# A change to a kernel

A Trainium2 kernel in Tile. Each change is traced through the code before it is run; then its result is given, and at the end why.

## The inputs

From the reference program:

~~~python
D_MODEL = 1024
BATCH = 1
SEQ = 256
DEPTH = 4
N_MIXERS = 3
HEAD_DIM = 64
ROT_DIM = HEAD_DIM // 4
ROPE_THETA = 500000.0
NORM_EPS = 1e-6
D_FF = 4 * D_MODEL
DIFF_HEADS = D_MODEL // (2 * HEAD_DIM)
DIFF_QK_WIDTH = DIFF_HEADS * 2 * HEAD_DIM
DIFF_V_DIM = 2 * HEAD_DIM
DIFF_IN = 2 * DIFF_QK_WIDTH + DIFF_HEADS * DIFF_V_DIM
DENSE_Q_BLOCK = 128
MOBA_HEADS = D_MODEL // HEAD_DIM
MOBA_BLOCK = 256
MOBA_TOPK = 3
MOBA_Q_CHUNK = 32
MOBA_IN = 3 * MOBA_HEADS * HEAD_DIM
SWA_HEADS = D_MODEL // HEAD_DIM
SWA_KV_HEADS = SWA_HEADS // 8
SWA_WINDOW = 128
SWA_Q_BLOCK = SWA_WINDOW
SWA_IN = (SWA_HEADS + 2 * SWA_KV_HEADS) * HEAD_DIM
N_DIFF = (DEPTH + 2) // 3
N_MOBA = (DEPTH + 1) // 3
N_SWA = DEPTH // 3
kernel_name = "hybrid_diff_moba_swa_sink_trunk"
_drawn_inputs = setup_inputs
def setup_inputs(seed: int = 0) -> dict:
    key = jax.random.key(seed)
    ks = jax.random.split(key, 24)
    f32 = jnp.float32
    nrm = lambda k, shape, scale: jax.random.normal(k, shape, f32) * scale
    x = jax.random.normal(ks[0], (BATCH, SEQ, D_MODEL), f32)
    positions = jnp.broadcast_to(jnp.arange(SEQ, dtype=jnp.int32)[None, :], (BATCH, SEQ))
    return {
        "x": x,
        "positions": positions,
        "attn_norm_g": 1.0 + nrm(ks[1], (DEPTH, D_MODEL), 0.02),
        "mlp_norm_g": 1.0 + nrm(ks[2], (DEPTH, D_MODEL), 0.02),
        "diff_w_in": nrm(ks[3], (N_DIFF, D_MODEL, DIFF_IN), D_MODEL ** -0.5),
        "diff_w_out": nrm(ks[4], (N_DIFF, DIFF_HEADS * DIFF_V_DIM, D_MODEL), (DIFF_HEADS * DIFF_V_DIM) ** -0.5),
        "diff_lam_q1": nrm(ks[5], (N_DIFF, HEAD_DIM), 0.1),
        "diff_lam_k1": nrm(ks[6], (N_DIFF, HEAD_DIM), 0.1),
        "diff_lam_q2": nrm(ks[7], (N_DIFF, HEAD_DIM), 0.1),
        "diff_lam_k2": nrm(ks[8], (N_DIFF, HEAD_DIM), 0.1),
        "diff_subln_g": 1.0 + nrm(ks[9], (N_DIFF, DIFF_V_DIM), 0.02),
        "moba_w_in": nrm(ks[10], (N_MOBA, D_MODEL, MOBA_IN), D_MODEL ** -0.5),
        "moba_w_out": nrm(ks[11], (N_MOBA, MOBA_HEADS * HEAD_DIM, D_MODEL), (MOBA_HEADS * HEAD_DIM) ** -0.5),
        "swa_w_in": nrm(ks[12], (N_SWA, D_MODEL, SWA_IN), D_MODEL ** -0.5),
        "swa_b_in": nrm(ks[13], (N_SWA, SWA_IN), 0.02),
        "swa_sinks": nrm(ks[14], (N_SWA, SWA_HEADS), 0.5),
        "swa_w_out": nrm(ks[15], (N_SWA, SWA_HEADS * HEAD_DIM, D_MODEL), (SWA_HEADS * HEAD_DIM) ** -0.5),
        "mlp_w_up": nrm(ks[16], (DEPTH, D_MODEL, D_FF), D_MODEL ** -0.5),
        "mlp_w_down": nrm(ks[17], (DEPTH, D_FF, D_MODEL), 0.5 * D_FF ** -0.5),
        "final_norm_g": 1.0 + nrm(ks[18], (D_MODEL,), 0.02),
    }
def setup_inputs(seed=0):
    import zlib
    import numpy as np
    out = dict(_drawn_inputs(seed))
    spreads = {}
    factors = {'mlp_norm_g': 3.19,
     'diff_subln_g': 3.591,
     'swa_b_in': 24.706,
     'swa_sinks': 20.581,
     'final_norm_g': 8.299}
    for name, (base, spread) in spreads.items():
        noise = np.random.default_rng([zlib.crc32(name.encode()), seed]).standard_normal(out[name].shape)
        drawn = base * np.exp(spread * noise) if base else spread * noise
        out[name] = __import__('jax').numpy.asarray(drawn.astype(out[name].dtype))
    for name, factor in factors.items():
        out[name] = (out[name] * factor).astype(out[name].dtype)
    return out
~~~

## The kernel

This version passes the check below. Parts that the changes do not touch are left out, as marked.

~~~python
import math
from contextlib import ExitStack
import numpy as np
import concourse.bass as bass
import concourse.tile as tile
from concourse import bass_isa, mybir
from concourse._compat import with_exitstack
from concourse.masks import make_identity
F32 = mybir.dt.float32
F32R = mybir.dt.float32r
I32 = mybir.dt.int32
AF = mybir.ActivationFunctionType
OP = mybir.AluOpType
AX = mybir.AxisListType
P = 128
D = 1024
S = 256
NT = S // P
DEPTH = 4
FF = 4096
HD = 64
# ... lines 22 to 25 left out
RAW = 4
SPLIT = 3
# ... lines 28 to 40 left out
def f(ap):
    return ap.bitcast(F32)
class Task:
    def __init__(self, engine, cost, do, after, lag, rank, take, order, name):
        self.lag, self.rank, self.order, self.name, self.ways = lag, rank, order, name, {engine: (cost, do)}
        self.after, self.take, self.gives, self.done = [x for x in after if x is not None], take or {}, [], 0.0
def after(x, engine):
    return x.lag if x.engine != engine else OWN if engine in ("DVE", "ACT") else 0.0
class Plan:
    def __init__(self, room):
        self.tasks, self.room, self.now, self.named = [], room, None, 0
    def add(self, engine, cost, do, after=(), lag=None, rank=1, take=None, named=True):
        lag = {"PE": 0.2, "POOL": 0.08}.get(engine, 0.13) if lag is None else lag
        t = Task(engine, cost, do, after, lag, rank, take, len(self.tasks), self.named if named else None)
        self.tasks.append(t)
        self.named += named
        return t
    def give(self, name, tasks, holder, i=0):
        back = [name, holder, i, len(tasks)]
        for t in tasks:
            t.gives.append(back)
    def forth(self, key):
        tokens = {k: [(0.0, x) for x in ids] for k, ids in self.room.items()}
        waits, ready, free, given = [len(t.after) for t in self.tasks], {}, {}, {}
        self.progress = 0.0
        def open_(t):
            t.from_ = {e: max([0.0] + [x.end + after(x, e) for x in t.after]) for e in t.ways}
            t.main = next(iter(t.ways))
            for engine in t.ways:
                ready.setdefault(engine, []).append(t)
# ... lines 71 to 117 left out
    def back(self, last):
        waits, ready, free, held = [len(t.before) for t in self.tasks], {}, {}, [0.0] * len(self.tasks)
# ... lines 120 to 151 left out
        last, found = self.forth(self.first_key), []
# ... lines 153 to 159 left out
        for self.now in sorted(self.tasks, key=lambda t: t.start):
            self.now.ways[self.now.engine][1]()
class Ordered:
    def __init__(self, tc, engine):
        self.tc, self.engine = tc, engine
# ... lines 165 to 170 left out
def trunk(ctx: ExitStack, tc: tile.TileContext, xT, gains, lams, swa_row, fng, weights, out):
    nc = tc.nc
    V, A, G, T = (Ordered(tc, x) for x in (nc.vector, nc.scalar, nc.gpsimd, nc.tensor))
    cst = ctx.enter_context(tc.tile_pool(name="cst", bufs=1))
    tiny = ctx.enter_context(tc.tile_pool(name="tiny", bufs=2))
    sb = ctx.enter_context(tc.tile_pool(name="sb", bufs=2))
    ps = ctx.enter_context(tc.tile_pool(name="ps", bufs=4, space=bass.MemoryType.PSUM))
    def bank(name, i=0):
        j = plan.now.got["wk"][i] if plan.now else 0
        return ps.tile([P, 512], F32, tag=f"wk{j}", name=name, bufs=1)
    def two_banks(name):
        return ps.tile([P, 2, 512], F32, tag="acc", name=name, bufs=2)
    def room(j, shape, name, dt=F32):
        return sb.tile(shape, dt, tag=f"slot{j}", name=name, bufs=1)
    def r3(n):
        return lambda t: t.rearrange("p (a b) -> p a b", a=n)
    plan = Plan({"wk": range(4), "acc": range(2), "raw": range(RAW), "w": range(SPLIT), "e": (4, 5),
                 "et": (6, 7, 12, 13), "q": (2, 3), "o": range(2), "ns": range(2), "sq": range(2)})
    add, give = plan.add, plan.give
    def act(n, do, after=(), more=0.0, **kw):
        return add("ACT", 0.105 + 0.00083 * n + more, do, after, **kw)
    def dve(n, do, after=(), more=0.0, **kw):
        return add("DVE", 0.072 + 0.00104 * n + more, do, after, **kw)
    PSUM, SCALED, SUMMED = -0.04, 0.09, 0.19
    def either(costs, to_act, to_dve, after=(), **kw):
# ... lines 196 to 199 left out
        A.activation(o, x, AF.Copy, scale=scale)
    def on_dve(o, x, scale):
        V.tensor_scalar(o, x, scale, None, op0=OP.mult)
    def pe(cost, do, after=(), rank=1, **kw):
        return add("PE", cost, do, after, rank=rank, **kw)
    main = [None, 0.0]
    def product(cost, do, after, take=None, named=True):
        main[0] = t = pe(cost, do, [*after, main[0]], 2, take=take, named=named)
        main[1] += cost
        t.done = main[1]
        return t
    def matmul(o, lhsT, rhs, start, stop):
        T.matmul(o, lhsT, rhs, start=start, stop=stop, skip_group_check=True)
    def transpose(o, x):
        T.transpose(o, x, ident)
    def mm3(o, lh, ll, rh, rl, start, stop):
        matmul(o, lh, rh, start, False)
# ... lines 217 to 245 stand in the diff
            s = slice(*self.cuts[h:h + 2])
            V.tensor_tensor(self.tiles["wlo"][:, s], self.tiles["raw"][:, s], f(self.tiles["whi"][:, s]), op=OP.subtract)
        def at(self, w, n, k):
            return r3(n)(self.tiles[("whi", "wlo")[w]])[:, k]
# ... lines 250 to 255 stand in the diff
        return pieces[-1]
    def release(x):
        give("w", [main[0]], x.hi[0])
    hT = [cst.tile([P, 512], F32, name=f"hT{j}") for j in range(4)]
    xv = xT.rearrange("(b p) t -> p b t", p=P)
    gn = cst.tile([P, 2 * DEPTH * 8 + 2 + NT], F32, name="gn")
    gv = gn[:, :2 * DEPTH * 8].rearrange("p (k l b) -> p k l b", k=2, l=DEPTH)
    sg = gn[:, 2 * DEPTH * 8:2 * DEPTH * 8 + 2]
    posi = gn[:, 2 * DEPTH * 8 + 2:].bitcast(I32)
    h_ready = [None] * 8
    def load_x(after):
        d = sum(x is not None for x in h_ready)
# ... lines 268 to 305 left out
    def rotary_tables():
        last = [add("GIVEN", 3.3, lambda: None, lag=0.0)]
        def tiny_op(do, more=0.05):
            last[:] = [dve(0, do, last, more, rank=4)]
        def small(do, more=0.0):
# ... lines 311 to 314 left out
        lo = cst.tile([P, NT, 8], F32, name="an_lo")
# ... lines 316 to 318 left out
        part = cst.tile([P, NT, 8], F32, name="turns_part")
        for turn, bits in ((2.0 ** 16 * math.pi, 10), (2.0 * math.pi, 9), (2.0 * math.pi, 20)):
            E, step = (G, small) if bits == 10 else (V, tiny_op)
            def less(x, c, E=E, step=step):
                if E is V:
                    step(lambda: V.scalar_tensor_tensor(x, q, -c, x, op0=OP.mult, op1=OP.add))
                else:
                    step(lambda: G.tensor_scalar(part, q, -c, None, op0=OP.mult))
                    step(lambda: G.tensor_tensor(x, x, part, op=OP.add))
# ... lines 328 to 344 left out
        tiny_op(lambda: V.scalar_tensor_tensor(ab, an, -1.0, an, op0=OP.mult, op1=OP.max))
        tiny_op(lambda: V.tensor_scalar(ab, ab, -1.0, math.pi / 2, op0=OP.mult, op1=OP.add))
        def sines():
            A.activation(sn, an, AF.Sin)
            A.activation(cc[:, :, 0:8], ab, AF.Sin)
        last[:] = [add("ACT", 1.6, sines, last, rank=4)]
        tiny_op(lambda: V.tensor_copy(cc[:, :, 8:16], cc[:, :, 0:8]))
        tiny_op(lambda: V.tensor_scalar(nsn, sn, -1.0, None, op0=OP.mult))
        return last[0]
    def lambdas(after):
        lam_init = [0.8 - 0.6 * math.exp(-0.3 * i) for i in (0, 3)]
        st = {}
        def load():
# ... lines 358 to 364 stand in the diff
        def last():
            V.tensor_tensor(nlam, st["ls"][:, 1], st["ls"][:, 0], op=OP.subtract)
            for s in range(2):
                V.tensor_scalar(nlam[:, s:s + 1], nlam[:, s:s + 1], -lam_init[s], None, op0=OP.add)
                V.tensor_scalar(sg[:, s:s + 1], sg[:, s:s + 1], 1.0 - lam_init[s], None, op0=OP.mult)
        a = add("DMA", 0.8, load, [after], lag=6.5)
        a = dve(512, first, [a], 0.2, rank=4)
        a = act(4, lambda: A.activation(st["ls"], st["ls"], AF.Exp), [a], 1.2, rank=4)
        return dve(0, last, [a], 0.4, rank=4)
    def rsqrt(y, x, n):
        t = tiny.tile([P, n], F32, tag="nw", name="nw", bufs=6)
        V.tensor_scalar(y.bitcast(I32), x.bitcast(I32), -0.5, 1597463007.0, op0=OP.mult, op1=OP.add)
        for _ in range(3):
            V.tensor_tensor(t, y, y, op=OP.mult)
# ... lines 379 to 381 left out
    class Normed:
        def __init__(self, gain):
            self.gain, self.both, self.acc = gain, [None] * 4, None
            self.x, self.r = (cst.tile([P, NT], F32, name=f"{x}{next(norms)}") for x in ("nx", "nr"))
            self.hi, self.lo, self.last = [None] * 8, [None] * 8, None
        def part(self, d, after, on_vector=False):
            j, b = d // 2, d % 2
            def high():
                if self.both[j] is None:
                    self.both[j] = sb.tile([P, 2, 2, S], F32R, tag=f"hg{j}", name=f"hg{j}", bufs=1)
                A.activation(self.both[j][:, b, 0], hT[j][:, S * b:S * b + S], AF.Copy, scale=self.gain[:, d:d + 1])
# ... lines 393 to 403 left out
        def sum(self, j, after, rank=1):
            st = {}
            def square():
                if j == 0:
                    self.acc = sb.tile([P, 512], F32, tag="acc2", name="acc2", bufs=1)
# ... lines 409 to 421 left out
        def row(self, rank=1):
            def do():
                self.s = sb.tile([P, S], F32, tag="rows", name="rows", bufs=1)
                G.partition_all_reduce(self.s, self.acc[:, :S], P, bass_isa.ReduceOp.add)
            held = add("DVE", 0.84, lambda: None, [self.last], lag=-0.84, rank=rank)
            return add("POOL", 1.95, do, [self.last, held], rank=rank)
        def column(self, rank=1):
            x = self.x
            def do():
                s = self.s.rearrange("p (t m) -> p t m", t=NT)
                V.tensor_tensor(s, s, ident[:, None, :].to_broadcast([P, NT, P]), op=OP.mult)
                V.tensor_reduce(x, s, axis=AX.X, op=OP.add)
                V.tensor_scalar(x, x, 1.0 / D, EPS, op0=OP.mult, op1=OP.add)
            return x, dve(512, do, [self.row(rank)], 0.48, rank=rank)
        def column_by_products(self):
            x = self.x
            st = {}
            def do():
                st["p"] = bank("p_sum")
                for t in range(NT):
                    matmul(st["p"][:, P * t:P * t + P], self.acc[:, P * t:P * t + P], ones, True, True)
            def done():
# ... lines 444 to 449 left out
        def factor(self, by_products):
# ... lines 451 to 454 left out
    PRODUCTS = ((0, 0), (1, 0), (0, 1))
    STEPS = (0.2267, 0.12)
    def proj(n, width):
        st, last = {}, []
# ... lines 459 to 465 left out
    def projected(n, w, st, ks, width=512, order=PRODUCTS):
        per, done = 2048 // width, []
        for at, (t, k, a, b) in enumerate((t, k, a, b) for k in ks for a, b in order for t in range(NT)):
            def do(t=t, k=k, a=a, b=b):
                if not st:
                    st["p"] = two_banks("p_in")
                matmul(st["p"][:, t, :width], n.both[k // 2][:, k % 2, a, P * t:P * t + P], w.at(b, per, k % per),
                       k + a + b == 0, k == 7 and (a, b) == order[-1])
# ... lines 474 to 476 left out
    def first_two(n):
        made, st, done, order = [], ({}, {}), ([], []), PRODUCTS[::2] + PRODUCTS[1:2]
        def load(y, h, parts, last):
            return add("DMA", 3.4 / parts, lambda: made[y].load(h, parts), last, lag=2.0, take={"raw": 1} if h == 0 else None)
        loads, last = [[] for _ in range(4)], []
# ... lines 482 to 487 left out
        for h in range(4):
            last = [load_x(last)]
            last = [load(2, h, 4, last)]
            loads[2] += last
        for h in range(2):
            last = [load(3, h, 2, last)]
            loads[3] += last
        for y in range(4):
            made.append(piece(parts=len(loads[y]), loads=loads[y], **{"cuts": (0, 512, 1024, 1536, 2048)} if y < 3 else {}))
        for k in range(4):
            for y in range(2):
                done[y].extend(projected(n, made[y], st[y], [k], order=order))
                if k == 3:
                    release(made[y])
        for y in range(2):
            done[y].extend(projected(n, made[2 + y], st[y], range(4, 8), order=order))
# ... lines 504 to 511 stand in the diff
        V.tensor_tensor(tb[:, :, :, 8:16], x[:, :, :, 0:8],
                        sn[:, :, None, :].to_broadcast([P, NT, nsub, 8]), op=OP.mult)
        V.tensor_tensor(x[:, :, :, 0:16], ta, tb, op=OP.add)
    def roped(x, nsub, after):
        return dve(96 * nsub, lambda: rope(x[0].rearrange("p t (s e) -> p t s e", e=HD), nsub), after, 0.34)
    COLS = (slice(1, 1 + P), slice(1 + P, 1 + 3 * P))
    def scores(q, k, both, mask, sinks, sums_of, after, begin=None):
        st = {}
        def products():
            st["p"] = [bank("p_s0"), bank("p_s1", 1)]
            (qh, ql), (kh, kl) = q(), k()
            for t, n in ((1, S), (0, P)):
                o = st["p"][t][:, :2 * n].rearrange("p (h m) -> p h m", h=2)
                a = slice(P * t, P * t + P)
# ... lines 526 to 531 left out
        first = pe(0.85 if both else 1.07, products, after, take={"wk": 2, "e": 1})
# ... lines 533 to 561 left out
        st = {}
        def do():
            st["p"] = bank("p_t")
            for j in range(3):
                transpose(st["p"][:, P * j:P * j + P], e()[:, 1 + P * j:1 + P * j + P])
# ... lines 567 to 571 left out
    class Keys:
        def __init__(self, both, after):
# ... lines 574 to 587 left out
        st = {}
        def do():
            st["p"] = bank("p_qk")
            for b in range(n):
                for t in range(NT):
                    transpose(st["p"][:, S * b + P * t:S * b + P * t + P], src(b, t))
        a = pe(0.225 * n, do, after, take={"wk": 1})
        return (lambda: st["p"][:, :S * n].rearrange("p (b m) -> p b m", m=S)), a
    class Queries:
        def __init__(self, both, src, after):
            p, a = turn(src, 2, after)
            def high():
                j = plan.now.got["q"][0]
                self.high = sb.tile([P, 2, S], F32R, tag=f"u{j - 2}", name="qh", bufs=1)
                self.both = room(j, [P, 2, 2, S], "qhl", F32R)
                A.activation(self.high, p(), AF.Copy, scale=0.125)
# ... lines 604 to 619 left out
        def high():
            for h, s in enumerate(HALVES):
                A.activation(keys.tiles[0][s, :n, h, :], p()[s], AF.Copy)
# ... lines 623 to 629 left out
        hi = add("ACT", 0.36 + 0.0017 * S * n, high, [a])
        lo = dve(2 * S * n, low, [hi], 0.3)
# ... lines 632 to 634 left out
        def __init__(self, slot):
            self.slot, self.parts, self.l0, self.et, self.ready, self.turn = slot, [None] * 8, {}, {}, {}, {}
# ... lines 637 to 673 left out
                ss = st["ss"] = tiny.tile([P, 2 * NT], F32, tag="ss", name="ss")
# ... lines 675 to 681 left out
                V.scalar_tensor_tensor(st["ss"], st["ss"], 1.0 / P, el, op0=OP.mult, op1=OP.add)
# ... lines 683 to 694 left out
            def high():
                st["both"] = room(14 + g, [P, 2, 2, S], "oo", F32R)
                A.activation(st["both"][:, :, 0], r3(2)(st["q"]), AF.Copy, scale=gain)
            def low():
                V.scalar_tensor_tensor(st["both"][:, :, 1], r3(2)(st["q"]), gain, f(st["both"][:, :, 0]),
                                       op0=OP.mult, op1=OP.subtract)
# ... lines 701 to 716 left out
        def __init__(self, mask, sinks):
            self.parts, self.mask, self.sinks, self.et, self.ready, self.turn = [None] * 8, mask, sinks, {}, {}, {}
# ... lines 719 to 761 left out
            def high():
                st["both"] = room(14 + g, [P, 2, 2, S], "oo", F32R)
                A.activation(st["both"][:, :, 0], r3(2)(st["p"]), AF.Copy)
            def low():
                V.tensor_tensor(st["both"][:, :, 1], r3(2)(st["p"]), f(st["both"][:, :, 0]), op=OP.subtract)
# ... lines 767 to 784 left out
        for at, c in enumerate((0, 1, "v", 2, 3, "v")):
# ... lines 786 to 822 left out
    def windowed(n, r, keys):
        st = {}
        def load():
# ... lines 826 to 829 left out
        loaded = add("DMA", 2.0, load, [main[0]], lag=2.0)
        negated = dve(0, lambda: V.tensor_scalar(st["rest"][:, 272:288], st["rest"][:, 256:272], -1.0, None, op0=OP.mult),
                      [loaded])
        class Sinks:
            def __init__(self, b):
                self.b = b
# ... lines 836 to 839 left out
        for c, (width, other, pairs) in enumerate(((512, S, (0,)), (256, 0, (1,)), (512, 0, (2, 3)))):
            p, last, begin = proj(n, width)
            got, tile = [], [lambda: room(0, [P, NT, 512], "vkq"), lambda: sb.tile([P, NT, S], F32, tag="o", name="qn"),
# ... lines 843 to 870 left out
    def joined(o, p, after):
        st = {}
        def cross():
            st["c"] = r3(2)(sb.tile([P, 512], F32, tag="cross", name="cross"))
            A.activation(st["c"], p()[..., S:], AF.Copy)
        a = act(512, cross, after, PSUM, rank=-1)
        return dve(512, lambda: V.tensor_tensor(o(), p()[..., :S], st["c"], op=OP.add), [a], 0.1, rank=-1)
    def out_proj(parts, n):
        banks, adds, begins = {}, [], []
        for g in range(4):
# ... lines 881 to 884 left out
            for a, d in order:
                def do(a=a, d=d, w=w, g=g):
                    if d // 4 not in banks:
                        banks[d // 4] = two_banks(f"p_d{d // 4}")
                    c, x = slice(P * d, P * d + P), parts[2 * g + a][2]
                    mm3(banks[d // 4][:, d // 2 % 2, S * (d % 2):S * (d % 2) + S], w.at(0, 2, a)[:, c], w.at(1, 2, a)[:, c],
                        x(0), x(1), g + a + d % 2 == 0, g + a == 4)
                t = product(0.36, do, [*parts[2 * g + a][:2], w.ready(0, 2, a), w.ready(1, 2, a)],
                            {"acc": 1} if g + a == 0 and d % 4 == 0 else None)
                if g + a == 0 and d % 4 == 0:
                    begins.append(t)
                if g == 3 and a and d % 4 == 3:
                    for j in (d // 2 - 1, d // 2):
                        s = dve(512, lambda j=j: V.tensor_tensor(hT[j], banks[j // 2][:, j % 2], hT[j], op=OP.add), [t],
                                rank=3)
                        adds.append(s)
                        n.part(2 * j, [s])
                        n.part(2 * j + 1, [s])
# ... lines 903 to 910 stand in the diff
            turn = (0, 1) if g % 2 == 0 else (1, 0)
            order = [(b, part, k) for part in turn for b in range(2) for k in range(8)]
            if g == 0:
                order = [(b, part, 4 * q + k) for q in range(2) for part in turn for k in range(4) for b in range(2)]
            for at, (b, part, k) in enumerate(order):
                def do(b=b, part=part, k=k, w=w, st=st, turn=turn):
                    if not st:
# ... lines 918 to 930 stand in the diff
                V.scalar_tensor_tensor(st["u"], st["t"], 0.0, st["t"], op0=OP.max, op1=OP.mult)
            def high(st=st, g=g):
                st["both"] = room(g, [P, 2, 2, S], "uu", F32R)
# ... lines 934 to 944 stand in the diff
            st = {}
            def to():
                st["y"] = sb.tile([P, 512], F32, tag="y", name="y")
                return r3(2)(st["y"])
            def scaled():
                V.tensor_tensor(r3(2)(st["y"]), r3(2)(st["y"]), row[0][:, None, :].to_broadcast([P, 2, S]), op=OP.mult)
                V.tensor_tensor(hT[j], st["y"], hT[j], op=OP.add)
            a = joined(to, p, [last])
            s = dve(1024, scaled, [a, row[1]], 0.2)
            n.part(2 * j, [s])
            n.part(2 * j + 1, [s])
            n.sum(j, [s])
            give("acc", [a], begin)
        for d in range(8):
            if d % 2 == 0:
                st = {}
            for h in range(2):
                w = piece()
                for part, k in ((part, k) for part in ((0, 1), (1, 0))[h] for k in range(16)):
                    def do(d=d, h=h, k=k, part=part, w=w, st=st):
                        if not st:
                            st["p"] = two_banks("p_down")
                        block_step(st["p"][:, d % 2], w.at(part, 16, k), us[16 * h + k][1](), part,
                                   h + k + part == 0, h == 1 and part == 0 and k == 15)
                    at = d % 2 + h + k + part
                    t = product(STEPS[part], do, [us[16 * h + k][0], w.ready(part, 16, k)], {"acc": 1} if at == 0 else None)
                    begin = t if at == 0 else begin
# ... lines 972 to 974 left out
    def stream_by_tokens():
        res, squares, last = [], [], None
        ends = main[0]
        def turns(x):
            if x == 0:
                res.extend(room(16 + t, [P, D], f"res{t}") for t in range(NT))
            squares.append(sb.tile([P, 2, 512], F32, tag=f"hg{2 + x}", name="squares", bufs=1))
            for j in range(2):
                V.transpose(squares[x][:, j], hT[2 * x + j])
        def moved(x, a):
            of = squares[x][32 * a:32 * a + 32].rearrange("p j (b t q k) -> p t q (j b) k", b=2, t=NT, q=4)
            for t in range(NT):
                for q in range(4):
                    to = res[t][32 * q:32 * q + 32, 512 * x:512 * x + 512].rearrange("p (c a k) -> p a c k", c=4, a=4)
                    A.activation(to[:, a], of[:, t, q], AF.Copy)
        for x in range(2):
            z = dve(1024, lambda x=x: turns(x), [ends, last], 0.1, named=False)
# ... lines 992 to 998 stand in the diff
        x = cst.tile([P, NT], F32, name="fx")
        r = cst.tile([P, NT], F32, name="fr")
        last = []
        def load():
            last.extend(sb.tile([P, D], F32, tag=f"hg{t}", name=f"last{t}", bufs=1) for t in range(NT))
            st["grow"] = sb.tile([P, D], F32, tag="hg2", name="grow", bufs=1)
            nc.sync.dma_start(st["grow"], bcast(fng, D))
        loaded = add("DMA", 1.0, load, [factor[1], res[1]], lag=2.0)
        squares, gained, ends_of = {0: [], 1: []}, {0: [], 1: []}, {}
# ... lines 1008 to 1014 stand in the diff
                             accum_out=ss[:, t, part:part + 1])
            a = dve(hi - lo, scaled, [*after, res[1], loaded], 0.15)
            ends_of[t] = [a]
            if hi - lo > S or lo % 512 == 0:
                squares[t].append(act(hi - lo, square, [a], SUMMED))
            else:
                plan.named += 1
            gained[t].append(dve(hi - lo, lambda: V.tensor_tensor(
                last[t][:, lo:hi], res[0][t][:, lo:hi], st["grow"][:, lo:hi], op=OP.mult), [a]))
            return a
        def gathered(t, p, after):
            def do():
                y = res[0][t][:, 512:]
                V.scalar_tensor_tensor(y, p(), factor[0][:, t:t + 1], y, op0=OP.mult, op1=OP.add)
            return dve(512, do, [after, res[1]], 0.15, named=False)
        def send(t):
            o = slice(t, t + 1)
            rows = slice(P * t, P * t + P)
# ... lines 1033 to 1043 left out
            def left():
                A.activation(last[t][:, :384], last[t][:, :384], AF.Copy, scale=r[:, o])
                A.dma_start(out[rows, :384], last[t][:, :384])
            def right():
                V.tensor_scalar(last[t][:, 384:], last[t][:, 384:], r[:, o], None, op0=OP.mult)
                nc.sync.dma_start(out[rows, 384:], last[t][:, 384:])
            a = dve(0, mean, squares[t][:2], 0.05)
            if t:
                a = dve(256, rest, [a, *ends_of[t]], 0.15, named=False)
            a = add("POOL", 0.55, power, [a])
            if t:
                act(384, left, [a, *gained[t]], SCALED)
                dve(320, right, [a, *gained[t]], SCALED)
# ... lines 1057 to 1095 stand in the diff
    row = cst.tile([P, S], F32, name="row")
    n = Normed(gv[:, 0, 0, :])
    for i in range(DEPTH):
        parts = mixer_layer(i, n)
        if i == 0:
            plan.named = 617
        n = Normed(gv[:, 1, i, :])
        adds = out_proj(parts, n)
        held = {}
        def then(g):
# ... lines 1106 to 1108 left out
            if g == 2 and i + 1 < DEPTH:
                s = n.row()
                def do(n=n):
                    V.tensor_scalar(row, n.s, 1.0 / D, EPS, op0=OP.mult, op1=OP.add)
                    V.reciprocal(row, row)
                held["row"] = (row, dve(1700, do, [s], 0.15))
            elif g == 2:
                factor = cst.tile([P, NT], F32, name="factor")
                other = cst.tile([P, 1], F32, name="other")
                x, a = n.column()
                held["factor"] = (factor, dve(0, lambda: V.reciprocal(factor, x), [a]))
                add("POOL", 0.6, lambda: G.tensor_tensor(other, factor[:, :1], minus_half[:, :1], op=OP.pow),
# ... lines 1121 to 1132 stand in the diff
def swa_columns(a):
    q, k, v = by_pairs(a[..., :1024]), a[..., 1024:1152], a[..., 1152:]
    return np.concatenate([v, k, q[..., :256]], axis=-1), q[..., 256:512], q[..., 512:]
def weight_pieces(arr):
    out = []
    def rows(w):
        out.append(w.reshape(-1, P, w.shape[1]).transpose(1, 0, 2).reshape(P, 2048))
    for i in range(DEPTH):
# ... lines 1141 to 1148 left out
        else:
            q, k, v = (wi[:, 1024 * j:1024 * j + 1024] for j in range(3))
            qk = [np.concatenate([x[:, 256 * c:256 * c + 256] for x in (q, k)], axis=1) for c in range(4)]
# ... lines 1152 to 1154 left out
            for w, h in order:
                rows(w[512 * h:512 * h + 512])
        for g in range(4):
            rows(wo[256 * g:256 * g + 256])
        up, down = arr("mlp_w_up")[i], arr("mlp_w_down")[i]
        for g in range(16):
            rows(up[:, 256 * g:256 * g + 256])
        if i + 1 < DEPTH:
            for d in range(8):
# ... lines 1164 to 1172 stand in the diff
    from concourse.bass_utils import run_bass_kernel_spmd
    def arr(name):
        return np.asarray(inputs[name])
    def blocks(g):
        return np.ascontiguousarray(np.moveaxis(g.reshape(*g.shape[:-1], 8, P), -1, 0))
    given = {
        "xT": arr("x")[0].T,
        "gains": np.concatenate(
            [blocks(arr("attn_norm_g")).reshape(P, -1), blocks(arr("mlp_norm_g")).reshape(P, -1),
             arr("diff_subln_g").T, arr("positions")[0].reshape(NT, P).T.view(np.float32)], axis=1),
        "lams": np.stack([arr("diff_lam_" + x) for x in ("q1", "k1", "q2", "k2")]),
        "swa_row": np.concatenate(
# ... lines 1185 to 1190 left out
    for name, a in given.items():
        a = np.ascontiguousarray(a)
        arrays[f"in_{name}"] = a
        args.append(nc.dram_tensor(f"in_{name}", a.shape, mybir.dt.from_np(a.dtype), kind="ExternalInput").ap())
    args.append(nc.dram_tensor("out", (S, D), F32, kind="ExternalOutput").ap())
    with tile.TileContext(nc) as tc:
        trunk(tc, *args)
    res = run_bass_kernel_spmd(nc, [arrays], core_ids=[0])
    return np.asarray(res.results[0]["out"])[None]
~~~

## The check

Each version is built for the chip and then run in the instruction-level simulator with its race detector on. The run must end, and the outputs must be finite and agree with the reference within bounds. A version can fail by a data race, a semaphore race, a deadlock, NaN or inf, wrong values, a read of memory that it has not written, or a refusal by the build. The simulator fills memory that was never written with NaN and refuses most reads of bytes that still belong to an earlier tile. Tile gives a tile its slot at its first write; tiles of one tag take their slots in the order in which the code first writes them, while other ready work may be reordered; a deadlock over slots is found when the kernel is built. The race detector takes semaphore waits and drains, with what follows from them, as order. Queue order serves between TensorE's matmuls and transposes, except in the row-tile case below; on another engine it does not order a compute instruction's write after an earlier compute instruction's read, whatever the distance. It also counts as data races, when nothing orders them, two engines on one PSUM bank and 32-partition quadrant, reads included; two matmuls from different row tiles of one tiling mode into one bank and quadrant; and two Pool instructions in which different Q7 cores both read or both write the same 16 partitions, the cores being counted from each operand's start partition. A wait on an engine's compute instruction covers its earlier compute instructions. Most reads of SBUF or PSUM bytes last written under another tensor's name are refused, padding included.

## Change 1, to the kernel above

~~~diff
--- before.py
+++ after.py
@@ -217,29 +217,36 @@
         matmul(o, lh, rl, False, False)
         matmul(o, ll, rh, False, stop)
     class Piece:
-        def __init__(self, i, parts=1, loads=None, cuts=(0, 1024, 2048)):
+        def __init__(self, i, parts=1, loads=None, cuts=(0, 1024, 2048), split=True):
             self.i, self.hi, self.lo = i, [], []
             self.cuts, self.tiles = cuts, {}
             load = loads or []
             for h in range(len(load), parts):
                 load.append(add("DMA", 3.2 / parts, lambda h=h: self.load(h, parts), load[-1:], lag=2.0,
                                 take={"raw": 1} if h == 0 else None, named=h == 0))
-            for h, (lo, hi) in enumerate(zip(cuts, cuts[1:])):
-                got = load[(hi - 1) * parts // 2048]
-                a = act(hi - lo, lambda h=h: self.high(h), [got, *self.hi[-1:]], take={"w": 1} if h == 0 else None, rank=3)
+            self.got = [load[(hi - 1) * parts // 2048] for hi in cuts[1:]]
+            self.loaded = load[0]
+            if split:
+                self.split(self.got)
+                give("raw", self.lo[-1:], load[0])
+        def split(self, got):
+            self.hi, self.lo = [], []
+            for h, (lo, hi) in enumerate(zip(self.cuts, self.cuts[1:])):
+                a = act(hi - lo, lambda h=h: self.high(h), [got[h], *self.hi[-1:]], take={"w": 1} if h == 0 else None, rank=3)
                 b = dve(hi - lo, lambda h=h: self.low(h), [a], rank=3)
                 self.hi.append(a)
                 self.lo.append(b)
-            give("raw", self.lo[-1:], load[0])
         def load(self, h, parts):
             if h == 0:
-                self.tiles["raw"] = sb.tile([P, 2048], F32, tag="raw", name=f"raw{self.i}", bufs=RAW)
+                j = plan.now.got["raw"][0]
+                self.tiles["raw"] = sb.tile([P, 2048], F32, tag=f"raw{j}", name=f"raw{self.i}", bufs=1)
             s = slice(2048 * h // parts, 2048 * (h + 1) // parts)
             nc.sync.dma_start(self.tiles["raw"][:, s], weights[self.i, :, s])
         def high(self, h):
             if h == 0:
+                j = plan.now.got["w"][0]
                 for t in ("whi", "wlo"):
-                    self.tiles[t] = sb.tile([P, 2048], F32R, tag=t, name=f"{t}{self.i}", bufs=SPLIT)
+                    self.tiles[t] = sb.tile([P, 2048], F32R, tag=f"{t}{j}", name=f"{t}{self.i}", bufs=1)
             s = slice(*self.cuts[h:h + 2])
             A.activation(self.tiles["whi"][:, s], self.tiles["raw"][:, s], AF.Copy)
         def low(self, h):
@@ -250,6 +257,18 @@
         def ready(self, w, n, k):
             last = (k + 1) * 2048 // n
             return (self.hi, self.lo)[w][sum(c < last for c in self.cuts[1:])]
+    class Form(Piece):
+        def __init__(self, of, got, number):
+            self.i, self.cuts, self.tiles, self.of = number, of.cuts, {}, of
+            self.split(got)
+        def high(self, h):
+            self.tiles["raw"] = self.of.tiles["raw"]
+            super().high(h)
+    def less(o, x, y, after):
+        def do(h):
+            s = slice(1024 * h, 1024 * h + 1024)
+            V.tensor_tensor(o.tiles["raw"][:, s], x.tiles["raw"][:, s], y.tiles["raw"][:, s], op=OP.subtract)
+        return [dve(1024, lambda h=h: do(h), [x[h] for x in after], rank=3, named=False) for h in range(2)]
     pieces = []
     def piece(**kw):
         pieces.append(Piece(len(pieces), **kw))
@@ -358,7 +377,7 @@
             st["lv"] = sb.tile([P, 4, 2, HD], F32, tag="y", name="lv")
             nc.sync.dma_start(st["lv"], bcast(lams, 8 * HD))
         def first():
-            lp = st["lp"] = sb.tile([P, 2, 2, HD], F32, tag="ropea", name="lp")
+            lp = st["lp"] = sb.tile([P, 2, 2, HD], F32, tag="ropea", name="lp", bufs=1)
             st["ls"] = cst.tile([P, 2, 2], F32, name="ls")
             V.tensor_tensor(lp, st["lv"][:, 0::2], st["lv"][:, 1::2], op=OP.mult)
             V.tensor_reduce(st["ls"], lp, axis=AX.X, op=OP.add)
@@ -504,8 +523,8 @@
             release(made[2 + y])
         return [(lambda t, y=y: st[y]["p"][:, t], done[y][-NT:], done[y][0]) for y in range(2)]
     def rope(x, nsub):
-        ta = sb.tile([P, NT, nsub, 16], F32, tag="ropea", name="ropea")
-        tb = sb.tile([P, NT, nsub, 16], F32, tag="ropeb", name="ropeb")
+        ta = sb.tile([P, NT, nsub, 16], F32, tag="ropea", name="ropea", bufs=1)
+        tb = sb.tile([P, NT, nsub, 16], F32, tag="ropeb", name="ropeb", bufs=1)
         V.tensor_tensor(ta, x[:, :, :, 0:16], cc[:, :, None, :].to_broadcast([P, NT, nsub, 16]), op=OP.mult)
         V.tensor_tensor(tb[:, :, :, 0:8], x[:, :, :, 8:16],
                         nsn[:, :, None, :].to_broadcast([P, NT, nsub, 8]), op=OP.mult)
@@ -903,8 +922,42 @@
                     give("acc", adds[-2:], begins[d // 4])
             release(w)
         return adds
-    def up_proj(n, then):
-        us = []
+    class Sums:
+        def __init__(self, g, first, second):
+            self.ready, self.tiles = {}, {}
+            (a, x), (b, y) = first, second
+            tags = (("y", 2), ("y", 2), ("ropea", 1)) if g == 1 else (("o", 2), ("o", 2), ("ropeb", 1))
+            def half(of, i):
+                return r3(2)(of["u"])[:, :, P * i:P * i + P]
+            def open_():
+                both = room(g - 1, [P, 2, 2, 2, P], "uu", F32R)
+                self.tiles.update({"a": both[:, 0], 1: both[:, 1]})
+            def high_a():
+                open_()
+                A.activation(self.tiles["a"][:, 0], half(x, 0), AF.Copy)
+            def low_a():
+                V.tensor_tensor(self.tiles["a"][:, 1], half(x, 0), f(self.tiles["a"][:, 0]), op=OP.subtract)
+            hi = act(256, high_a, [a], named=False)
+            self.ready["a"] = dve(256, low_a, [hi], named=False)
+            def raw(i):
+                return f(self.tiles[i][:, 1])
+            def sums():
+                for i, (tag, bufs) in enumerate(tags):
+                    self.tiles[2 + i] = sb.tile([P, 2, 2, P], F32R, tag=tag, name="ss", bufs=bufs)
+                V.tensor_tensor(self.tiles[1][:, 1], half(x, 1), half(y, 1), op=OP.add)
+                V.tensor_tensor(self.tiles[2][:, 1], raw(1), half(x, 0), op=OP.subtract)
+            def others():
+                V.tensor_tensor(self.tiles[3][:, 1], half(x, 0), half(x, 1), op=OP.subtract)
+                V.tensor_tensor(self.tiles[4][:, 1], half(y, 0), raw(2), op=OP.subtract)
+            s = dve(512, sums, [a, b, hi], 0.15, named=False)
+            s = dve(512, others, [s], 0.15, named=False)
+            self.used = [s, self.ready["a"]]
+            for i in range(1, 5):
+                hi = act(256, lambda i=i: A.activation(self.tiles[i][:, 0], raw(i), AF.Copy), [s], named=False)
+                self.ready[i] = dve(256, lambda i=i: V.tensor_tensor(
+                    self.tiles[i][:, 1], raw(i), f(self.tiles[i][:, 0]), op=OP.subtract), [hi], named=False)
+    def up_proj(n, then, forms=None):
+        us, pair, read, done, used = [], {}, [None, None], [], {}
         for g in range(16):
             w = piece()
             st = {}
@@ -918,13 +971,15 @@
                         st["p"] = two_banks("p_up")
                     block_step(st["p"][:, b], w.at(part, 8, k)[:, P * b:P * b + P], n.both[k // 2][:, k % 2], part,
                                k == 0 and part == turn[0], k == 7 and part == turn[1])
-                t = product(STEPS[part], do, [n.lo[k], w.ready(part, 8, k)], {"acc": 1} if at == 0 else None)
+                held = [read[-2]] if forms is not None and at == 0 else []
+                t = product(STEPS[part], do, [n.lo[k], w.ready(part, 8, k), *held], {"acc": 1} if at == 0 else None)
                 begin = t if at == 0 else begin
             release(w)
             def sum_to(st=st):
                 st["t"] = sb.tile([P, 512], F32, tag="relu", name="relu")
                 return r3(2)(st["t"])
-            a = joined(sum_to, lambda st=st: st["p"], [t])
+            a = joined(sum_to, lambda st=st: st["p"], [t, *(done[-2:-1] if forms is not None else [])])
+            read.append(a)
             give("acc", [a], begin)
             def squared(st=st, g=g):
                 st["u"] = sb.tile([P, 512], F32, tag=f"u{g % 2}", name="u", bufs=1)
@@ -934,11 +989,25 @@
                 A.activation(st["both"][:, :, 0], r3(2)(st["u"]), AF.Copy)
             def low(st=st):
                 V.tensor_tensor(st["both"][:, :, 1], r3(2)(st["u"]), f(st["both"][:, :, 0]), op=OP.subtract)
-            a = dve(512, squared, [a])
+            done.append(dve(512, squared, [a, *(used[g - 2] if forms is not None and g > 1 else [])]))
+            a = done[-1]
+            if forms is not None and g < 4:
+                if g % 2:
+                    forms.append(Sums(g, pair, (a, st)))
+                pair = (a, st)
+                if g % 2 == 0:
+                    then(g)
+                    us += [None, None]
+                    continue
             a = act(512, high, [a])
             a = dve(512, low, [a])
+            used[g] = [a]
+            if forms and g in (1, 3):
+                used[g] = used[g - 1] = [a, *forms[-1].used]
             us += [(a, lambda st=st, b=b: st["both"][:, b]) for b in range(2)]
             then(g)
+        if forms is not None:
+            forms.append(read)
         return us
     def down_proj(us, n, row):
         def into(j, p, last, begin):
@@ -992,7 +1061,7 @@
             for a in range(4):
                 last = add("ACT", 1.7, lambda x=x, a=a: moved(x, a), [z], named=False)
         return res, last
-    def down_out(us, factor):
+    def down_out(us, factor, forms):
         st = {}
         res = stream_by_tokens()
         ss = cst.tile([P, NT, 4], F32, name="fss")
@@ -1008,7 +1077,7 @@
         def ended(t, p, lo, hi, part, after):
             def scaled():
                 y = res[0][t][:, lo:hi]
-                V.scalar_tensor_tensor(y, p(), factor[0][:, t:t + 1], y, op0=OP.mult, op1=OP.add)
+                V.scalar_tensor_tensor(y, p()[:, lo % 512:lo % 512 + hi - lo], factor[0][:, t:t + 1], y, op0=OP.mult, op1=OP.add)
             def square():
                 sq = sb.tile([P, 512], F32, tag="sq", name="sq")
                 A.activation(sq[:, :hi - lo], res[0][t][:, lo:hi], AF.Square, scale=1.0 / math.sqrt(D),
@@ -1057,39 +1126,138 @@
             else:
                 act(D, whole, [a, *gained[t]], SCALED)
                 plan.named += 1
+        b11, b12 = piece(split=False), piece(split=False)
+        early = [piece()]
+        b22 = piece(split=False)
+        early.append(piece())
+        b21 = piece(split=False)
+        early += [piece(), piece()]
+        got11, got12, got22, got21 = (x.got for x in (b11, b12, b22, b21))
+        part, read = {}, forms[-1]
+        part[1] = Form(b11, got11, 1)
+        t1 = less(b11, b12, b11, [got12, part[1].lo])
+        part[5] = Form(b11, t1, 5)
+        t3 = less(b12, b22, b12, [got22, t1])
+        t2 = less(b11, b22, b11, [got22, part[5].lo])
+        part[6] = Form(b11, t2, 6)
+        part[7] = Form(b12, t3, 7)
+        part[3] = Form(b22, got22, 3)
+        t4 = less(b11, b21, b11, [got21, part[6].lo])
+        part[4] = Form(b11, t4, 4)
+        part[2] = Form(b21, got21, 2)
+        give("raw", [part[4].lo[1]], b11.loaded)
+        give("raw", [part[7].lo[1]], b12.loaded)
+        give("raw", [part[3].lo[1], t2[1], t3[1]], b22.loaded)
+        give("raw", [part[2].lo[1], t4[1]], b21.loaded)
+        left = {1: "a", 2: (0,), 3: 4, 4: (1,), 5: 1, 6: 2, 7: 3}
+        sums, at, begin, began, z = {}, {}, {}, set(), None
+        def bank_of(x):
+            if x not in sums:
+                if x in (1, 5, 3, 8):
+                    sums[x] = bank(f"p_{x}")
+                else:
+                    both = two_banks("p_last")
+                    sums.update({y: both[:, j] for j, y in enumerate((6, 7) if x in (6, 7) else (2, 4))})
+            return sums[x]
+        def taken(x):
+            if x in begin:
+                return None
+            for y in ((x,) if x in (1, 5, 3, 8) else (6, 7) if x in (6, 7) else (2, 4)):
+                begin[y] = None
+            return {"wk": 1} if x in (1, 5, 3, 8) else {"acc": 1}
+        def start(x):
+            new = x not in began
+            began.add(x)
+            return new
+        def strassen(i):
+            nonlocal z
+            w = part[i]
+            for k in range(4):
+                g, b = k // 2, k % 2
+                form, new = left[i], start(i)
+                def do(k=k, g=g, b=b, form=form, new=new):
+                    if isinstance(form, tuple):
+                        u, s = us[4 * g + 2 + b][1](), slice(P * form[0], P * form[0] + P)
+                        hi, lo = u[:, 0, s], u[:, 1, s]
+                    else:
+                        x = forms[g].tiles[form]
+                        hi, lo = x[:, 0, b], x[:, 1, b]
+                    mm3(bank_of(i), hi, lo, w.at(0, 4, k), w.at(1, 4, k), new, False)
+                need = us[4 * g + 2 + b][0] if isinstance(form, tuple) else forms[g].ready[form]
+                take = taken(i)
+                z = product(0.68, do, [need, w.ready(1, 4, k), *(read[-1:] if i == 6 else [])], take, named=False)
+                if take:
+                    begin[i] = z
+                at[i] = z
+            release(w)
+        def plain(w, c, q, last):
+            nonlocal z
+            ends = []
+            steps = [(t, k, 0, 512) for k in range(4) for t in range(NT)]
+            if c and last:
+                steps = [(0, k, 0, 512) for k in range(4)] + [(1, k, x, x + S) for x in (0, S) for k in range(4)]
+            for t, k, lo, hi in steps:
+                apart, x = c and last and t, ((2, 4), (3, 8))[c][t]
+                new = k == 0 if apart else start(x)
+                def do(t=t, k=k, lo=lo, hi=hi, apart=apart, new=new, x=x):
+                    if apart and lo + k == 0:
+                        sums.update({(1, x): bank("p_end", x // S) for x in (0, S)})
+                    u, s = us[4 * q + k][1](), slice(P * t, P * t + P)
+                    mm3((sums[1, lo] if apart else bank_of(x))[:, lo:hi], u[:, 0, s], u[:, 1, s],
+                        w.at(0, 4, k)[:, lo:hi], w.at(1, 4, k)[:, lo:hi], new, last and k == 3)
+                take = {"wk": 2} if apart and lo + k == 0 else None if apart else taken(x)
+                z = product(0.68 if hi - lo > S else 0.36, do, [us[4 * q + k][0], w.ready(1, 4, k), *(read[-2:-1] if take and x == 2 else [])],
+                            take, named=lo == 0)
+                if take and not apart:
+                    begin[x] = z
+                if last and k == 3:
+                    ends.append((t, lo, hi, z))
+            release(w)
+            return ends
+        def shared():
+            x = {}
+            def first():
+                for y, tag in enumerate(("cross", "cross", "relu")):
+                    x[y] = sb.tile([P, 512], F32, tag=tag, name="common")
+                A.activation(x[0], sums[1], AF.Copy)
+            def into(t, c, y):
+                o = res[0][t][:, 512 * c:512 * c + 512]
+                return lambda: V.scalar_tensor_tensor(o, x[y], factor[0][:, t:t + 1], o, op0=OP.mult, op1=OP.add)
+            def add_to(y, p, z):
+                return lambda: V.tensor_tensor(x[y], sums[p], x[z], op=OP.add)
+            a = act(512, first, [at[1], res[1]], PSUM, named=False)
+            give("wk", [a], begin[1])
+            ready = [dve(512, lambda: into(0, 0, 0)(), [a, factor[1]], named=False)]
+            a = dve(512, add_to(0, 6, 0), [*ready, at[6]], named=False)
+            b = dve(512, add_to(1, 5, 0), [a, at[5]], named=False)
+            ready.append(dve(512, lambda: into(0, 1, 1)(), [b], named=False))
+            a = c = dve(512, add_to(0, 7, 0), [b, at[7]], named=False)
+            ready.append(dve(512, lambda: into(1, 0, 0)(), [a], named=False))
+            a = dve(512, add_to(2, 5, 0), [a], named=False)
+            give("wk", [a], begin[5])
+            ready.append(dve(512, lambda: into(1, 1, 2)(), [a], named=False))
+            return ready
+        strassen(1)
+        strassen(5)
+        plain(early[0], 0, 2, False)
+        strassen(6)
+        strassen(7)
+        plain(early[1], 0, 3, False)
+        strassen(3)
+        strassen(4)
+        plain(early[2], 0, 4, False)
+        strassen(2)
+        ready = shared()
+        plain(early[3], 0, 5, False)
         for c in range(2):
-            banks, ends = {}, []
-            for q in range(8):
-                w = piece()
-                steps = [(t, k) for k in range(4) for t in range(NT)]
-                steps = [(t, k, 0, 512) for t, k in steps]
-                if q == 7 and c:
-                    steps = [(0, k, 0, 512) for k in range(4)] + [(1, k, x, x + S) for x in (0, S) for k in range(4)]
-                for at, (t, k, lo, hi) in enumerate(steps):
-                    apart = c and q == 7 and t
-                    def do(t=t, k=k, w=w, q=q, c=c, banks=banks, lo=lo, hi=hi, apart=apart):
-                        if apart and lo + k == 0:
-                            banks.update({(1, x): bank("p_end", x // S) for x in (0, S)})
-                        if not banks:
-                            if c:
-                                banks.update({x: bank("p_last", x) for x in range(NT)})
-                            else:
-                                both = two_banks("p_last")
-                                banks.update({x: both[:, x] for x in range(NT)})
-                        u, s = us[4 * q + k][1](), slice(P * t, P * t + P)
-                        mm3(banks[(1, lo) if apart else t][:, lo:hi], u[:, 0, s], u[:, 1, s], w.at(0, 4, k)[:, lo:hi], w.at(1, 4, k)[:, lo:hi],
-                            (k if apart else q + k) == 0, q + k == 10)
-                    z = product(0.68 if hi - lo > S else 0.36, do, [us[4 * q + k][0], w.ready(1, 4, k)],
-                                {("wk" if c else "acc"): 2 if c else 1} if q + at == 0 else
-                                {"wk": 2} if apart and lo + k == 0 else None, named=lo == 0)
-                    if c and q == 6 and t and k == 3:
-                        before_end = gathered(t, lambda banks=banks: banks[1], z)
-                    if q == 7 and k == 3:
-                        ends.append((t, lo, hi, z))
-                release(w)
-            for t, lo, hi, z in ends:
-                ended(t, lambda t=t, lo=lo, hi=hi, banks=banks: banks[(1, lo) if (1, lo) in banks and t else t][:, lo:hi],
-                      512 * c + lo, 512 * c + hi, c + (lo > 0), [ends[-1][-1]] if c == 0 else [z, before_end] if t else [z])
+            for q in range(6 - 4 * c, 8):
+                ends = plain(piece(), c, q, q == 7)
+                if c and q == 6:
+                    before_end = gathered(1, lambda: sums[8], z)
+            for t, lo, hi, end in ends:
+                ended(t, lambda t=t, lo=lo, hi=hi, c=c: sums[1, lo] if c and t else sums[((2, 4), (3, 8))[c][t]],
+                      512 * c + lo, 512 * c + hi, c + (lo > 0),
+                      [*ready, *([ends[-1][-1]] if c == 0 else [end, before_end] if t else [end])])
                 if c and hi == 512:
                     send(t)
     made = {}
@@ -1121,12 +1289,13 @@
                     [held["factor"][1]])
             elif g == 3 and i + 1 == DEPTH:
                 plan.named += 8
-        us = up_proj(n, then)
+        forms = [] if i + 1 == DEPTH else None
+        us = up_proj(n, then, forms)
         if i + 1 < DEPTH:
             n = Normed(gv[:, 0, i + 1, :])
             down_proj(us, n, held["row"])
         else:
-            down_out(us, held["factor"])
+            down_out(us, held["factor"], forms)
     plan.run()
 def by_pairs(a):
     return np.moveaxis(a.reshape(*a.shape[:-1], 2, 8, HD), -3, -2).reshape(a.shape)
@@ -1164,9 +1333,10 @@
                 for h in range(2):
                     rows(down[2048 * h:2048 * h + 2048, P * d:P * d + P])
         else:
-            for c in range(2):
-                for q in range(8):
-                    rows(down[512 * q:512 * q + 512, 512 * c:512 * c + 512])
+            a, b = (np.concatenate([down[x:x + 256], down[x + 512:x + 768]]) for x in (0, 256))
+            at = [down[512 * q:512 * q + 512, 512 * c:512 * c + 512] for c in range(2) for q in range(2, 8)]
+            for w in (a[:, :512], a[:, 512:], at[0], b[:, 512:], at[1], b[:, :512], *at[2:]):
+                rows(w)
     return out
 def kernel(**inputs):
     import concourse.bacc as bacc
~~~

### Trace

1. The hunks in order.
- `Piece`: `split` becomes optional; raw, whi and wlo get one tag per token (`raw{j}`, `whi{j}`, `wlo{j}`, `bufs=1`).
- `Form` splits another piece's raw tile again; `less` subtracts raw tiles in place.
- `ropea`, `ropeb` go to `bufs=1`.
- `Sums`: Strassen left operands in slot0 and slot2 and in tags y, o, ropea, ropeb.
- `up_proj`: in the last layer g=0 and g=2 skip the split; new plan edges.
- `ended`: slices `p()` itself.
- `down_out`: seven products over FF rows 0..1023, plain products for q=2..7, and `shared`.
- The host reorders the last layer's down weights.

2. Algebra. Is the Strassen-Winograd scheme right? A11 is `half(x,0)` (tokens 0, g even), A12 is `half(y,0)`, A21 is `half(x,1)`, A22 is `half(y,1)`.
- Form 1 = A21+A22 = S1. Form 2 = S1−A11 = S2. Form 3 = A11−A21 = S3. Form 4 = A12−S2 = S4.
- T1 = B12−B11 goes into b11, T3 = B22−B12 into b12, T2 = B22−T1 into b11, and t4 = B21−T2 = −T4.
- P1 = A11·B11, P5 = S1·T1, P6 = S2·T2, P7 = S3·T3, P3 = S4·B22, P4 = A22·(−T4), P2 = A12·B21.
- `shared`: x0 = P1 into C11; x0 = P1+P6 = U2; x1 = U2+P5 into C12; x0 = U2+P7 = U3 into C21; x2 = U3+P5 into C22.
- Banks: (t0,c0) is 2, (t1,c0) is 4, (t0,c1) is 3, (t1,c1) is 8.
- So C11 = P1+P2, C21 = U3−A22·T4, C12 = U4+P3, C22 = U3+P5. These are the correct identities.

3. Row pairing. `a` is rows 0..255 and 512..767, so k=0,1 belong to g=0 and k=2,3 to g=2. `forms[0]` pairs g=0,1 and `forms[1]` pairs g=2,3, with `g = k // 2`. For the tuple forms, `us[4g+2+b]` gives us[2], us[3] (g=1) and us[6], us[7] (g=3), which match `b` rows 256.. and 768... The `None` entries us[0,1,4,5] are never indexed, since `plain` has q≥2 and reads us[8] upward.

4. Weight order. The host sends a[:, :512], a[:, 512:], at[0], b[:, 512:], at[1], b[:, :512], then at[2..11]. The device creates b11, b12, early0 (q2), b22, early1 (q3), b21, early2 (q4), early3 (q5). That matches, and at[4], at[5] are c=0, q=6,7. For c=1 the host holds q=2..7 in at[6..11]. The loop is `range(6 - 4 * c, 8)`: c=0 gives 6,7 and c=1 gives 2..7. The count is 8+2+6 = 16 pieces, equal to the host's 16.

5. Accumulation flags. Bank 2 is first written by `plain(early[0])` with `start(2)` true; `strassen(2)` later gets `new` false and accumulates. Bank 4 behaves the same way. Bank 3 starts in `strassen(3)`, and c=1, t=0 adds to it. Bank 8 starts at q=2 of c=1. The two halves of `two_banks` are separate banks, so each start clears only its own. In the apart tiles, `p_end` 0 and 1 are separate banks, started at k==0. `ended` slices `lo % 512`: for lo=768 that is 256:512 of `sums[1,256]`, the columns that were written.

6. PSUM tokens. wk: bank 1 takes one, bank 5 one, bank 3 one, bank 8 the fourth. `shared` gives 1 and 5 back, and `p_end` takes those two. acc: (2,4) takes one and (6,7) the other, neither given back, and nothing afterwards takes acc. `begin[1]` and `begin[5]` are set because `take` is non-empty. Four wk banks and two acc pairs make eight banks. `taken(x)` for x=4 returns None, since `begin[4]` was marked with 2.

7. w tokens (3). Split tasks chain through raw overwrites: part5 needs t1, which needs only `part[1].lo`. The product order is 1, 5, early0, 6, 7, early1, 3, 4, early2, 2. Could part 3, ready at `got22`, and early pieces take all three w tokens before the part that the chain needs? part1, early0 and part3 could be held together. Part1 is released after `strassen(1)`, and the freed token must go to part5 rather than early1. The lines of `forth` that pick the taker (71 to 117) are left out. Creation order puts early1 before part5, but early1 needs a raw token first.

8. raw tokens (4). b11, b12, early0 and b22 take all four. early0's raw returns after its split, and early1 may load. If early0, part3 and early1 then held w, part5 would starve: early0 is released only after `strassen(5)`. Whether the plan permits this depends on the unseen selection; a stall there would surface at build. It is possible, and not shown.

9. Slots in `Sums`. `room(g-1)` uses slot0 and slot2, freed by the skipped splits; shape [2,2,2,128] fp32r is 4 KiB, the same as `uu`. The g=1 forms take y, y, ropea; the g=3 forms take o, o, ropeb. Each tile is 2 KiB. They live until `strassen(3)`. In the last layer `down_proj` is not called, so y is not needed again; layer 3's mixer has finished with o and rope. ropea and ropeb grow to at least 2 KiB but drop to one buffer, so growth is small.

10. Tag u. `u0` of g=0 is read by `Sums` at g=1. `squared` of g=2 waits on `used[0]`, set at g=1 to `[a, *forms[-1].used]`. `used[2]` is set at g=3, before g=4 reads it. Program order therefore places the readers first. `hi` of high_a is covered through `ready["a"]`.

11. `shared` tiles: cross twice and relu once, default `bufs=2`, likely after all `joined` calls, though the only plan edge seen is that bank 1 starts after the up products. x0 is written by ACT and x1 later by DVE. The last `cross` tiles, those of g=14 and g=15, are released by DVE work that does not depend on the `shared` tiles. ACT reads bank 1 alone; banks 5, 6 and 7 are read by DVE alone.

12. Operand legality. Each `add_to` has one PSUM input. `self.tiles[i][:, 1]` is an F32R output with fp32 inputs, the form `low` already has, and it is read back through `f`. The new point is that S1 and S2 are first written as float32r into the low half. Does that write round them to the narrow format? The Trainium skill does not say. If it rounds, `raw(i)` equals its high copy, the low part is zero, and S1..S4 lose their low bits, also inconsistently between forms. That affects one quarter of the contraction of the last layer only, with error at the float32r precision; the bounds are not printed. The risk stays open.

13. Writers before readers. Both halves of every form are written: for forms 1 to 4 low by `sums`/`others`, high by ACT, low again in place; for `"a"` by `high_a` and `low_a`. The tiles y, y are first written in code order (2 in `sums`, then 3 in `others`). `Form.high` binds the raw tile at emission, after its load. `less` waits per half on `lo[h]`, which follows `hi[h]`; t3 overwrites b12 half h after `t1[h]` has read it. `res[1]` is reached by `into` through `first`.

14. Weighing. Algebra, indices, flags and bank counts close on printed lines. Open are the token stall of step 8 and the rounding of step 12, neither certain. The riskiest new access is the in-place overwrite of b11's raw tile, closed by `less(b11, b22, b11, [got22, part[5].lo])` and its siblings. The forecast is a pass.

Verdict before the run: it passes the check (chance of passing: 62 in 100).

### Result

The version read memory that it had not written, or went out of bounds.

~~~text
RuntimeError: Attempt to read data for sbuf tensor res0_10342 (id: 1383) accessed memory that's potentially conflicting with
  - oo_9068 (line 184, id: 1220)
~~~

## Trying a fix

The message says that a read of `res0` touched bytes still belonging to `oo`. Both come from `room`: `res0` is slot 16, which `room(14 + g, ...)` gives the `oo` tile at g=2. Eight `moved(x, a)` tasks fill `res`, each only columns `to[:, a]` of one half. Each waits on `[z]` alone, and `stream_by_tokens` returns the last, x=1, a=3, as `res[1]`. That task orders `moved(0, 3)` and both `turns`, but not the six moves with a=0, 1, 2. Nothing waits on those six, so the plan may emit them later. The old readers came late; `shared`, new here, reads `res[0][0]` through `into(0, 0, 0)` early. A repair can make `res[1]` stand for all eight moves. Chaining them at the source also covers `gathered`, `ended`, and `load`, whose `grow` reuses tag `hg2` of `squares`.

~~~diff
--- before.py
+++ after.py
@@ -1060,5 +1060,5 @@
             z = dve(1024, lambda x=x: turns(x), [ends, last], 0.1, named=False)
             for a in range(4):
-                last = add("ACT", 1.7, lambda x=x, a=a: moved(x, a), [z], named=False)
+                last = add("ACT", 1.7, lambda x=x, a=a: moved(x, a), [z, last], named=False)
         return res, last
     def down_out(us, factor, forms):
~~~

With `[z, last]` each move follows the one before it, so `res[1]` implies that every column of both `res` tiles is written before `into` reads them. No tile or token is added, and the first `last` is None, which `Task` drops. The chain changes the plan's order on ACT, and `first` may hold banks 1 and 5 longer, but no cycle arises. The larger risk is hidden: S1 to S4 pass through float32r writes, which may cost accuracy. Chance of passing: 72 in 100.

The patched version passed the check.

The run confirms that chaining the moves removes the refused read and that no other failure shows in the check; the patched version was not run on a chip. It cures the fault. The planner loses its freedom to place the moves of one x independently, and all of the change stays. The same shape stands in `give("raw", self.lo[-1:], load[0])`: `lo[-1]` has no plan edge from `lo[0]`. No run faulted it.

## Why change 1 failed

Tasks are emitted by `sorted(self.tasks, key=lambda t: t.start)`, so a handle is sure to cover only the tasks that it depends on. Before the change planned time alone protected these lines: the first reader waited for the 64 products of c=0, at 0.68 each, against 8 × 1.7 of moves. `into` can now follow the 4 of `strassen(1)`. The lines of `forth` that choose the start times are left out, so which of the six moves came late is not shown. A chip obeying that order would let a late `moved` copy erase the added term.

The trace in hindsight. Step 13 stopped short. Its sentence "`res[1]` is reached by `into` through `first`." is true, but the step took it as enough: it assumed that `res[1]` stands for every write of `res`. No step listed the writers, although the loop that reassigns `last` and the emission by start time are both printed. Step 9 visited slots 0 and 2 but not slots 16 and 17.

Step 14 therefore named the wrong access as riskiest. Step 7 says that t1 "needs only `part[1].lo`"; it also needs `got12`. The risks left open in steps 8 and 12 lie in lines that the patched version keeps, and neither failed the check there.

To carry over. When a change adds an earlier reader of a tile in a kernel whose planner emits tasks by start time, list every task that writes the bytes it reads and check that the reader depends on all of them, directly or through the handles that it waits on. A `last` variable reassigned in a loop covers only the writers chained to it.
